# A change to a kernel

A Trainium2 kernel in raw Bass. Each change is traced through the code before it is run; then its result is given, and at the end why.

## The inputs

From the reference program:

~~~python
D_MODEL = 1024
BATCH = 1
SEQ = 128
DEPTH = 2
DEC_BATCH = 1
DEC_SEQ = 256
PAST_LEN = 128
GRID_W = 64
N_MIX = (DEPTH + 1) // 2
N_CONV = DEPTH // 2
MLA_HEADS = 8
MLA_NOPE = 64
MLA_ROPE = 32
MLA_V = 64
Q_LORA = 384
KV_LORA = 256
ROPE_BASE = 10000.0
Q_BLOCK = 128
RET_HEADS = 8
RET_DK = 64
RET_DV = 64
RET_CHUNK = 128
EVEN_SPLITS = (Q_LORA, KV_LORA, MLA_ROPE, RET_HEADS * RET_DK, RET_HEADS * RET_DK,
               RET_HEADS * RET_DV, RET_HEADS * RET_DV)
IN_EVEN = sum(EVEN_SPLITS)
MIX_WIDTH = MLA_HEADS * MLA_V + RET_HEADS * RET_DV
CONV_W = 3
D_FF = 2816
N_EXPERTS = 8
TOP_K = 2
D_FF_EXPERT = 2816
ALPHA = (2.0 * DEPTH) ** 0.25
BETA = (8.0 * DEPTH) ** -0.25
kernel_name = 'hybrid_mla_retention_shortconv_diffusion_step'
~~~

The reference program's inputs, by name, type and shape:

~~~text
x_prompt: float32 [1, 128, 1024]
x_sample: float32 [1, 256, 1024]
c: float32 [1, 1024]
cache_ckv: float32 [1, 1, 128, 256]
cache_kpe: float32 [1, 1, 128, 32]
state_ret_fwd: float32 [1, 1, 8, 64, 64]
state_ret_bwd: float32 [1, 1, 8, 64, 64]
c_ctx: float32 [1024]
w_mod: float32 [2, 1024, 6144]
b_mod: float32 [2, 6144]
ln_g: float32 [2, 2, 1024]
ln_b: float32 [2, 2, 1024]
w_in_mix: float32 [1, 1024, 2720]
q_a_gain: float32 [1, 384]
kv_a_gain: float32 [1, 256]
w_q_b: float32 [1, 384, 768]
w_kv_b: float32 [1, 256, 1024]
ret_decay_fwd: float32 [1, 8]
ret_decay_bwd: float32 [1, 8]
w_out_mix: float32 [1, 1024, 1024]
w_in_conv: float32 [1, 1024, 3072]
conv_w: float32 [1, 3, 1024]
w_out_conv: float32 [1, 1024, 1024]
ffn_gate: float32 [1, 1024, 2816]
ffn_up: float32 [1, 1024, 2816]
ffn_down: float32 [1, 2816, 1024]
router_w: float32 [1, 1024, 8]
router_b: float32 [1, 8]
exp_gate: float32 [1, 8, 1024, 2816]
exp_up: float32 [1, 8, 1024, 2816]
exp_down: float32 [1, 8, 2816, 1024]
~~~

## The kernel

This version passes the check below. Parts that the changes do not touch are left out, as marked.

~~~python
from contextlib import ExitStack
import numpy as np
import concourse.bass as bass
from concourse import mybir
from concourse.bass import ds
F32 = mybir.dt.float32
F32R = mybir.dt.float32r
I32 = mybir.dt.int32
ALU = mybir.AluOpType
ACT = mybir.ActivationFunctionType
AX = mybir.AxisListType.X
P = 128
D = 1024
KD = D // P
TILES = 3
T_ALL = TILES * P
# ... lines 17 to 22 left out
N_EXP = 8
# ... lines 24 to 45 left out
FFN_UNITS = 3 * PAIRS
GATHER_AT = FFN_UNITS - 5
MOD_CHUNKS = [(layer, v, h) for layer in (0, 1) for v in range(6) for h in (0, 1)]
# ... lines 49 to 57 left out
MOD_LAST = [22, 23]
# ... lines 59 to 65 left out
    def add(name, n, key=None):
        at[name if key is None else (name, key)] = len(out)
        out.extend((name, key, i) for i in range(n))
# ... lines 69 to 97 left out
STREAM, AT = _stream()
U_MOE = len(STREAM)
# ... lines 100 to 106 left out
def _constants():
    i = np.arange(P, dtype=np.float32)
    row, col = i[:, None], i[None, :]
# ... lines 110 to 146 left out
def weight_unit(w, n, expert=None):
# ... lines 148 to 151 left out
    def rows(mat, k0):
# ... lines 153 to 170 left out
    if name == "mod":
        layer, v, half = MOD_CHUNKS[key]
# ... lines 173 to 187 left out
def unit_parts(n):
    name, key, _ = STREAM[n] if n < U_MOE else ("moe", None, 0)
# ... lines 190 to 193 left out
def build(nc, t, outs):
    ctx = ExitStack()
    with ctx:
        sems = {}
        def sem(name):
            if name not in sems:
                sems[name] = ctx.enter_context(nc.semaphore(name))
            return sems[name]
        KB = 1024
# ... lines 203 to 212 left out
        def place(name, shape, dtype, where, offset=0):
            return nc.alloc_sbuf_tensor_at(name, shape, dtype, offset=where + offset)
        def own(name, shape, dtype=F32):
            words = int(np.prod(shape[1:]))
            return place(name, shape, dtype, region((words * 4 + 31) // 32 * 32))
# ... lines 218 to 220 left out
        R_X = region(12 * KB)
        X = place("X", [P, TILES, D], F32, R_X)
        R_H, R_G, R_P, R_Y = region(24 * KB), region(24 * KB), region(36 * KB), region(12 * KB)
# ... lines 224 to 236 left out
        small = own("small", [P, 64])
# ... lines 238 to 256 left out
        last_rows = place("last_rows", [P, 2, D], F32, R_H, 0)
        ln_rows = place("ln_rows", [P, 2, D], F32, R_G, 0)
# ... lines 259 to 287 left out
        conv_c = place("conv_c", [P, 2, T_ALL], F32, R_P, 24 * KB)
        zpad = place("zpad", [P, 2, T_ALL + 4], F32, R_P, 27 * KB)
        conv_y = place("conv_y", [P, 2, T_ALL], F32, R_P, 31 * KB)
        hfT = place("hfT", [P, KD, T_ALL], F32, R_P, 0)
        rt = place("rt", [P, 12, TILES, N_EXP], F32, R_P, 24 * KB)
        mix = [place(f"mix_{x}", [P, TILES, HD], F32, R_Y, o * KB) for x, o in (("att", 0), ("ret", 6))]
        Y = place("Y", [P, TILES, D], F32, R_Y)
        mixT = [place(f"mixT_{x}", [P, KD, T_ALL], F32R, R_H, o * KB) for x, o in (("hi", 0), ("lo", 12))]
        kNT = [place("kNT_hi", [P, 4, 4 * P], F32R, R_S), place("kNT_lo", [P, 4, 4 * P], F32R, R_X)]
        mask_c = place("mask_c", [P, 4, P], F32, R_S, 4 * KB)
        y_st = [place(f"y_{x}", [P, 4, PAIR], F32R, R_P, o * KB) for x, o in (("hi", 0), ("lo", 4))]
        y_last = [gT[0][:, 4 * x:4 * x + 4, P:T_ALL] for x in (0, 1)]
        g_rows = place("g_rows", [P, KD, T_ALL], F32, R_G, 12 * KB)[:, 0:4, P:T_ALL]
        g_rows_more = place("g_rows_more", [P, 4, PAIR], F32, R_P, 8 * KB)
# ... lines 302 to 306 left out
        prod_dense = place("prod_dense", [P, 3, WIDE], F32, R_G, 18 * KB)
        prod_exp = place("prod_exp", [P, 2, WIDE], F32, R_S)
        prod_exp_more = place("prod_exp_more", [P, 1, WIDE], F32, R_COND_T, 1536)
# ... lines 310 to 319 stand in the diff
        mv = own("mv", [P, TILES, 4])
        den = own("den", [P, TILES, HEADS])
        mx = own("mx", [P, 2, 2])
        ps = ctx.enter_context(nc.psum_tensor("ps", [P, 8, 512], F32))
# ... lines 324 to 326 left out
        def act_split(act, n, e=None):
# ... lines 328 to 330 left out
            for part, cols in enumerate(unit_parts(n)):
                act.wait_ge(sem(f"raw_landed{n % RAW}_{part}"), val(16 * (n // RAW + 1), 16 * FFN_UNITS // RAW, e))
                nc.scalar.copy(w_hi[:, s, cols], raw[:, n % RAW, cols]).then_inc(sem("w_hi_ready"), 1)
        def dve_split(dve, n, e=None):
            s = n % SPLIT
            for part, cols in enumerate(unit_parts(n)):
# ... lines 337 to 339 left out
        def splitter(one):
            done = [0]
            def upto(n):
                while done[0] < min(n + AHEAD + 1, U_MOE + AHEAD + 1):
# ... lines 344 to 368 stand in the diff
                    one(eng, U_MOE + u + AHEAD, e)
            elif e < N_EXP - 1:
                one(eng, U_MOE + u + AHEAD, e)
        class Weights:
            def __init__(self, pe, n, e=None):
                pe.wait_ge(sem("w_ready"), val(2 * n + 2, 2 * FFN_UNITS, e))
                self.hi, self.lo = w_hi[:, n % SPLIT, :], w_lo[:, n % SPLIT, :]
# ... lines 376 to 385 left out
        def mod_sums(g):
            if g in MOD_MID:
                return proj[:, 2, 0:HD]
            return m4_last[MOD_LAST.index(g)][:, :] if g in MOD_LAST else m4[:, :]
# ... lines 390 to 393 left out
        def _(sp):
            def load(n, e=None):
                for (nk, src), (part, cols) in zip(weight_unit(t, n, e), enumerate(unit_parts(n))):
# ... lines 397 to 400 left out
                    sp.dma_start(dst, src).then_inc(sem(f"raw_landed{n % RAW}_{part}"), 16)
            def rows(at, n, part, src, name="rows_in"):
# ... lines 403 to 418 left out
            for i in range(TILES):
                sp.wait_ge(sem(f"y_ready{i}"), 1)
                dst = outs[0][0] if i == 0 else outs[1][0, (i - 1) * P:i * P, :]
                sp.dma_start(dst, X[:, i, :]).then_inc(sem("y_stored"), 16)
# ... lines 423 to 429 left out
        def _(pool):
            step = [0]
            def chain(ins):
                step[0] += 1
                ins.then_inc(sem("pool_step"), 1)
                pool.wait_ge(sem("pool_step"), step[0])
            def get(dst, src, name):
                pool.dma_start(dst, src).then_inc(sem(name), 16)
# ... lines 438 to 451 left out
            pool.tensor_tensor(small[:, 8:14], small[:, 0:6], cst("mhalf")[:, 0:6], ALU.pow).then_inc(sem("rms_pow"), 1)
# ... lines 453 to 456 left out
            for which, c0 in enumerate((C_RQ, C_RK)):
                for i in range(TILES):
                    pool.wait_ge(sem("ret_proj_in"), TILES * which + i + 1)
                    v = proj[:, i, c0:c0 + HD].rearrange("p (h d) -> p h d", h=HEADS)
                    cs = ret_tab[:, 0, i:i + 1, :].broadcast_to([P, HEADS, DV])
                    sn = ret_tab[:, 1, i:i + 1, :].broadcast_to([P, HEADS, DV])
# ... lines 463 to 467 left out
            get(mask_c[:, :, :], t["masks"].rearrange("p (a n) -> p a n", a=4), "mask_in")
            for d_, name in enumerate(("state_ret_fwd", "state_ret_bwd")):
                get(states[d_][64 * d_:64 * d_ + 64, :, :], t[name][0, 0].rearrange("h d v -> d h v"), "s0_in")
            get(gate_bias_mid[:, :], t["b_mod"][0][2 * D:3 * D].unsqueeze(0).broadcast_to([P, D]), "gbias_in")
            get(X[:, 0, :], t["x_prompt"][0], "x_in")
            get(X[:, 1:3, :], t["x_sample"][0].rearrange("(t p) d -> p t d", p=P), "x_in")
            pool.wait_ge(sem("sctx_ready"), 1)
            for d_ in (0, 1):
                get(outs[4 + d_][0, 0].rearrange("h d v -> d h v"), s_ctx[64 * d_:64 * d_ + 64, :, :], "small_out")
            for i in range(TILES):
                pool.wait_ge(sem("hn_var"), i + 1)
                pool.tensor_tensor(small[:, 24:32], small[:, 16:24], cst("mhalf"), ALU.pow).then_inc(sem("hn_pow"), 1)
            for k in range(4):
                layer, sub = k // 2, k % 2
# ... lines 482 to 496 stand in the diff
                    get(gate_bias[:, :], t["b_mod"][nl][nv * D:(nv + 1) * D].unsqueeze(0).broadcast_to([P, D]), "gbias_in")
                for i in range(TILES):
                    if k == 3 and i == 2:
                        pool.wait_ge(sem("x_ready"), TILES * k + 1)
                        pool.wait_ge(sem("ln_rows_in"), 32 * (k + 1))
                        chain(pool.tensor_tensor(X[:, 0, :], X[:, 0, :], last_rows[:, 0, :], ALU.mult))
                        pool.tensor_tensor(X[:, 0, :], X[:, 0, :], last_rows[:, 1, :], ALU.add).then_inc(sem("y_ready0"), 1)
                    pool.wait_ge(sem("ln_var"), TILES * k + i + 1)
                    pool.tensor_tensor(mv[:, i, 3:4], mv[:, i, 2:3], cst("mhalf")[:, 0:1], ALU.pow).then_inc(sem("ln_pow"), 1)
# ... lines 506 to 512 stand in the diff
                        chain(pool.tensor_tensor(X[:, i, :], X[:, i, :], ln_rows[:, 0, :], ALU.mult))
                        pool.tensor_tensor(X[:, i, :], X[:, i, :], ln_rows[:, 1, :], ALU.add).then_inc(sem("x_full"), 1)
            pool.wait_ge(sem("small_out"), 16 * 4)
        @block.tensor
        def _(pe):
            mm = nc.tensor.matmul
            pending = []
            def mod_products(g):
# ... lines 521 to 525 left out
                for half in (0, 1):
                    w = Weights(pe, AT["mod", g] + half)
                    for k in range(4):
                        kc, cols = 4 * half + k, slice(k * 512, (k + 1) * 512)
                        mm(ps[:, 6, :], st_cond[:, kc, :], w.hi[:, cols], start=kc == 0, stop=False)
                        last = mm(ps[:, 6, :], st_cond[:, kc, :], w.lo[:, cols], start=False, stop=kc == KD - 1)
                    w.used(last)
            def mod_post(g, conds=(0, 1)):
                place_ = MOD_ORDER.index(g)
                pe.wait_ge(sem("m4_ready"), place_ + 1)
                posts = MOD_POSTS[place_]
                if posts >= 1:
                    pe.wait_ge(sem("post_done"), posts)
                if g in GATES:
                    pe.wait_ge(sem("selrow_ready"), 1)
                    pe.wait_ge(sem("m4_lo"), GATES.index(g) + 1)
                    hi, lo = gate_parts(g)
                    for cond in (0, 1):
                        mm(ps[:, 7 - cond, :], selrow[:, cond, :], hi, start=True, stop=False)
                        mm(ps[:, 7 - cond, :], selrow[:, cond, :], lo, start=False,
                           stop=True).then_inc(sem("post_ready"), 1)
                elif MOD_CHUNKS[g][1] % 3 == 2:
                    for cond in conds:
                        if cond:
                            pe.wait_ge(sem("post_done"), posts + 1)
                        mm(ps[:, 7, :], selrow[:, cond, :].bitcast(F32), mod_sums(g),
                           start=True, stop=True).then_inc(sem("post_ready"), 1)
                else:
                    for k in range(4):
                        last = mm(ps[:, 7, 2 * k:2 * k + 2], mod_sums(g)[:, k * P:(k + 1) * P], cst("selcol"),
                                  start=True, stop=True)
                    last.then_inc(sem("post_ready"), 1)
# ... lines 558 to 565 left out
            def turn_x(k, tiles=range(TILES)):
                for i in tiles:
                    if k:
                        pe.wait_ge(sem("x_ready"), TILES * (k - 1) + i + 1)
                    for half in (0, 1):
# ... lines 571 to 574 left out
                        last.then_inc(sem("xT_ready"), 1)
# ... lines 576 to 698 left out
            def scores(m):
# ... lines 700 to 704 left out
                rows, rr = slice(64 * (h % 2), 64 * (h % 2) + 64), slice(32 * (h % 4), 32 * (h % 4) + 32)
# ... lines 706 to 989 left out
            def ready_conv(k):
                if k == 0:
                    pe.wait_ge(sem("by_lo"), KD)
# ... lines 993 to 996 left out
            mod_post(MOD_LAST[0], (0,))
            pe.wait_ge(sem("rtr_in"), 32)
            turn_x(3, (0, 1))
            for i in range(TILES):
# ... lines 1001 to 1003 left out
                for k in range(KD):
                    last = mm(ps[:, 6, i * N_EXP:(i + 1) * N_EXP], hfT[:, k, i * P:(i + 1) * P], rtr_w[:, k, :],
                              start=k == 0, stop=k == KD - 1)
# ... lines 1007 to 1015 left out
            for lag in range(TILES):
                mm(ps[:, 6, lag * N_EXP:TILES * N_EXP], rank_tab[:, 1 if lag else 0, :],
                   rt[:, 0, 0:TILES - lag, :], start=lag == 0, stop=lag == TILES - 1)
# ... lines 1019 to 1025 stand in the diff
                pe.wait_ge(sem("sel_ready"), g + 1)
                for half in (0, 1):
                    cols = slice(half * 512, half * 512 + 512)
# ... lines 1029 to 1033 left out
            def turn_rows(g, bank, rows):
                for half in (0, 1):
                    pe.wait_ge(sem("g_in"), g * 2 + 2)
                    for k in range(4):
                        kc = 4 * half + k
                        last = nc.tensor.transpose(ps[:, bank + half, k * P:(k + 1) * P],
                                                   rows[:, kc // 2, kc % 2 * P:(kc % 2 + 1) * P], ident)
# ... lines 1041 to 1045 left out
            def scatter(q, bank, slot, y, steps):
                if 0 in steps:
                    pe.wait_ge(sem("yst_lo"), q + 1)
                for m in steps:
                    i, half = m // 2, m % 2
                    pe.wait_ge(sem("y_added"), q * 6 + (m + 5))
                    out = ps[:, bank + m % 2, :].rearrange("p (a n) -> p a n", a=2)
                    for x in (0, 1):
# ... lines 1054 to 1072 stand in the diff
                        pe.wait_ge(sem("selT_ready"), g)
                        gather(g, bank)
                        turn_rows(g, bank, g_rows_more)
                        pe.wait_ge(sem("g_hi"), g * 2 + 2)
                        pe.wait_ge(sem("g_lo"), g * 2 + 2)
# ... lines 1078 to 1087 stand in the diff
                            pe.wait_ge(sem("pT_lo"), val(PAIRS + PAIRS, PAIRS, e))
                        else:
                            pe.wait_ge(sem("y_added"), scat0 * 6 + (6 * (tiles if tiles > 1 else 0) + 12))
                        gather(tiles0 + tiles, bank)
                    elif u == GATHER_AT + 2:
                        turn_rows(tiles0 + tiles, bank, g_rows)
                def scatters(phase):
                    if tiles == 1:
# ... lines 1096 to 1115 stand in the diff
        def _(act):
            split = splitter(lambda n: act_split(act, n))
            step = [0]
            def chain(ins):
                step[0] += 1
                ins.then_inc(sem("act_step"), 1)
                act.wait_ge(sem("act_step"), step[0])
# ... lines 1123 to 1129 left out
            def modulate(norm, shift, scale, dst=None):
                for n in range(2 * TILES):
                    i, half = n // 2, n % 2
                    done = 2 * TILES * norm + n
                    cols = slice(i * P, (i + 1) * P)
                    act.wait_ge(sem("xT_ready"), done + 1)
# ... lines 1136 to 1162 left out
            for c, (c0, width) in enumerate(PROJ_CHUNKS[:2]):
# ... lines 1164 to 1169 left out
                if c == 0:
                    act.wait_ge(sem("lsig_in"), 1)
                    nc.scalar.activation(small[:, 48:64], small[:, 32:48], ACT.Exp).then_inc(sem("lsig_exp"), 1)
            act.wait_ge(sem("proj_in"), 2)
            for i in range(TILES):
                for j, (a, b) in enumerate(((C_Q, Q_LORA), (C_KV, KV_LORA))):
                    if i + j:
                        act.wait_ge(sem("rms_ss"), 2 * i + j)
                    nc.scalar.activation(junk[:, 0:b], proj[:, i, a:a + b], ACT.Square,
                                         accum_out=small[:, 16 + 3 * j + i:17 + 3 * j + i]).then_inc(sem("rms_ss"), 1)
# ... lines 1180 to 1192 left out
            for m in range(15):
# ... lines 1194 to 1211 left out
                else:
                    nc.scalar.copy(qNT[0][:, m - 11, :], ps[:, b, 0:T_ALL]).then_inc(sem("mla_in"), 1)
            for k in range(2):
                act.wait_ge(sem("qR_turned"), k + 1)
                nc.scalar.copy(qRT[0][:, k, :], ps[:, 3 + k, 0:T_ALL]).then_inc(sem("qRT_hi"), 1)
# ... lines 1217 to 1281 left out
            def mix_hi(chunks):
                for k in chunks:
                    act.wait_ge(sem("mix_turned"), k + 1)
                    nc.scalar.copy(mixT[0][:, k, :], ps[:, 6 + k % 2, 0:T_ALL]).then_inc(sem("mixT_hi"), 1)
# ... lines 1286 to 1345 left out
            for f in range(4):
                for third in range(3):
                    unit = AT["conv", (f, third)]
                    split(unit)
                    for j in (0, 1):
# ... lines 1351 to 1355 left out
                        if third == 0:
                            if f:
                                act.wait_ge(sem("z_ready"), 2 * (f - 1) + j + 1)
                            nc.scalar.copy(conv_c[:, j, :], ps[:, m % 6, 0:T_ALL]).then_inc(sem("conv_c_in"), 1)
# ... lines 1360 to 1364 left out
            modulations(MOD_LAST)
# ... lines 1366 to 1370 left out
            for n in range(2 * TILES):
                i, q = n // 2, n % 2
                act.wait_ge(sem("Ht_turned"), n + 1)
# ... lines 1374 to 1380 stand in the diff
                    nc.scalar.copy(rows[:, 2 * half:2 * half + 2, :],
                                   ps[:, bank + half, :].rearrange("p (a n) -> p a n", a=2)).then_inc(sem("g_in"), 1)
            def gathered_hi(g, bank, s):
                for half in (0, 1):
                    act.wait_ge(sem("g_turned"), g * 2 + (half + 1))
                    nc.scalar.copy(gT[0][:, 4 * half:4 * half + 4, s * P:(s + 1) * P],
                                   ps[:, bank + half, :].rearrange("p (k n) -> p k n", k=4)).then_inc(sem("g_hi"), 1)
            def selection_in(g, bank, slot):
# ... lines 1389 to 1396 stand in the diff
                    selection_in(tiles0, bank, tiles - 1)
                    for s in range(1, tiles):
                        g = tiles0 + s
                        rows_in(g, bank, g_rows_more)
                        gathered_hi(g, bank, s)
                        selection_in(g, bank, tiles - 1 - s)
                def splits(u):
# ... lines 1404 to 1409 stand in the diff
                        gathered_hi(tiles0 + tiles, bank, 0)
                def stage(phase, u):
                    if tiles == 1 and phase == 0:
                        return
                    act.wait_ge(sem("w_used"), val(expert_unit(u), FFN_UNITS, e))
                    for s in range(tiles):
                        last = phase == 1 and s == tiles - 1
                        if not last:
                            act.wait_ge(sem("y_out"), (scat0 + (1 + phase * tiles + s)) * 6)
                        b = 2 if tiles == 1 else 2 * s
# ... lines 1420 to 1430 stand in the diff
            split = splitter(lambda n: dve_split(dve, n))
            step = [0]
            tt, ts = nc.vector.tensor_tensor, nc.vector.tensor_scalar
            stt = nc.vector.scalar_tensor_tensor
            def chain(ins):
                step[0] += 1
                ins.then_inc(sem("dve_step"), 1)
                dve.wait_ge(sem("dve_step"), step[0])
            def mod_out(g, conds=(0, 1)):
                layer, v, half = MOD_CHUNKS[g]
                posts = MOD_POSTS[MOD_ORDER.index(g)]
                if v % 3 == 2:
# ... lines 1443 to 1446 left out
                    if half == 0:
                        dve.wait_ge(sem("gbias_in"), 16 * (2 * layer + v // 3 + 1))
                    for cond in conds:
                        dve.wait_ge(sem("post_ready"), posts + cond + 1)
                        cols = slice(half * 512, half * 512 + 512)
                        bias = gate_bias_mid if g in MOD_MID else gate_bias_last if g in MOD_LAST else gate_bias
                        bank = 7 - cond if g in GATES else 7
                        tt(gate_bc[:, cond, cols], ps[:, bank, :], bias[:, cols], ALU.add).then_inc(sem("post_done"), 1)
                else:
                    dve.wait_ge(sem("post_ready"), posts + 1)
                    bcol = (cols0[:, R_BMOD:R_BMOD + 48] if layer == 0 else cols1[:, 0:48])
                    b = bcol[:, v * KD + 4 * half:v * KD + 4 * half + 4].unsqueeze(2).broadcast_to([P, 4, 2])
                    src = ps[:, 7, 0:8].rearrange("p (k c) -> p k c", c=2)
                    slot = 4 * layer + 2 * (v // 3) + v % 3
                    stt(mod_col[:, slot, 4 * half:4 * half + 4, :], src, float(v % 3), b, ALU.add, ALU.add).then_inc(sem("post_done"), 1)
# ... lines 1462 to 1471 left out
            def fold(k, posts):
                shift, scale = mod_col[:, 2 * (k + 1), :, :], mod_col[:, 2 * (k + 1) + 1, :, :]
                g, b = (cols1[:, 48 + 32 * v + 8 * k:56 + 32 * v + 8 * k].unsqueeze(2).broadcast_to([P, KD, 2]) for v in (0, 1))
                dve.wait_ge(sem("post_done"), posts)
                tmp = small[:, 16:32].rearrange("p (k c) -> p k c", c=2)
# ... lines 1477 to 1482 stand in the diff
                    part = (slice(None), slice(4 * half, 4 * half + 4), slice(i * P, (i + 1) * P))
                    dve.wait_ge(sem("hT_hi"), 2 * TILES * norm + n + 1)
                    tt(hT[1][part], hf[:, n % 2, :, :], hT[0][part].bitcast(F32), ALU.subtract).then_inc(sem("hT_ready"), 1)
            def layer_norm(k, summed, ready):
# ... lines 1487 to 1491 left out
                def moments(i):
                    if k:
                        dve.wait_ge(sem("x_full"), TILES * (k - 1) + i + 1)
# ... lines 1495 to 1497 left out
                    chain(stt(X[:, i, :], X[:, i, :], alpha, Y[:, i, :], ALU.mult, ALU.add))
                    nc.vector.bn_stats(stats[:, i, 0, :], X[:, i, 0:512])
                    chain(nc.vector.bn_stats(stats[:, i, 1, :], X[:, i, 512:D]))
                    chain(nc.vector.bn_aggr(mv[:, i, 0:2], stats[:, i, :, :].rearrange("p a n -> p (a n)")))
                    ts(mv[:, i, 2:3], mv[:, i, 1:2], LN_EPS, None, ALU.add).then_inc(sem("ln_var"), 1)
                def normalise(i):
                    if k == 3 and i:
                        dve.wait_ge(sem("ln_rows_in"), 32 * (k + 1))
                        chain(stt(X[:, i, :], X[:, i, :], mv[:, i, 0:1], last_rows[:, 0, :], ALU.subtract, ALU.mult))
                        dve.wait_ge(sem("ln_pow"), TILES * k + i + 1)
                        stt(X[:, i, :], X[:, i, :], mv[:, i, 3:4], last_rows[:, 1, :], ALU.mult, ALU.add).then_inc(sem(f"y_ready{i}"), 1)
                        return
                    dve.wait_ge(sem("ln_pow"), TILES * k + i + 1)
                    ts(X[:, i, :], X[:, i, :], mv[:, i, 0:1], mv[:, i, 3:4], ALU.subtract, ALU.mult).then_inc(sem("x_ready"), 1)
# ... lines 1512 to 1527 left out
            for g, (src, o) in enumerate(((cond_hi, 0), (cond_lo, 0), (cond_hi, 8), (cond_lo, 8))):
                nc.vector.tensor_copy(st_cond[:, :, 32 * g:32 * g + 32],
                                      src[:, o:o + 8].bitcast(F32).unsqueeze(2).broadcast_to([P, KD, 32])).then_inc(sem("cond_ready"), 1)
# ... lines 1531 to 1538 left out
            ts(small[:, 32:48], small[:, 32:48], 1.0, None, ALU.mult).then_inc(sem("lsig_in"), 1)
            def log_sigmoid():
# ... lines 1541 to 1552 left out
                stt(lg[:, :], pl, -2.0, lg[:, :], ALU.mult, ALU.add).then_inc(sem("lg_ready"), 1)
# ... lines 1554 to 1562 left out
            ts(small[:, 3:6], small[:, 19:22], 1.0 / KV_LORA, RMS_EPS, ALU.mult, ALU.add).then_inc(sem("rms_ms"), 1)
# ... lines 1564 to 1567 left out
            for i in range(TILES):
                stt(proj[:, i, C_KV:C_KV + KV_LORA], proj[:, i, C_KV:C_KV + KV_LORA], small[:, 11 + i:12 + i],
                    kv_gain[:, :], ALU.mult, ALU.mult)
                ts(proj[:, i, 0:Q_LORA], proj[:, i, 0:Q_LORA], small[:, 8 + i:9 + i], None, ALU.mult).then_inc(sem("ckv_ready"), 1)
# ... lines 1572 to 1580 left out
            nc.vector.tensor_copy(kpe4[:, 3, 1:4, :], kpe4[:, 3, 0:1, :].broadcast_to([P, 3, ROPE])).then_inc(sem("kpe4_ready"), 1)
# ... lines 1582 to 1605 left out
            for m in range(11, 15):
                dve.wait_ge(sem("mla_in"), m + 1)
                tt(qNT[1][:, m - 11, :], ps[:, m % 6, 0:T_ALL], qNT[0][:, m - 11, :].bitcast(F32), ALU.subtract).then_inc(sem("mla_lo"), 1)
            for k in range(2):
                dve.wait_ge(sem("qRT_hi"), k + 1)
                tt(qRT[1][:, k, :], ps[:, 3 + k, 0:T_ALL], qRT[0][:, k, :].bitcast(F32), ALU.subtract).then_inc(sem("qRT_lo"), 1)
# ... lines 1612 to 1614 left out
            def maximum(m):
# ... lines 1616 to 1621 left out
                ts(mx[:, m % 2, 1:2], mx[:, m % 2, 0:1], -ATT_SCALE, None, ALU.mult).then_inc(sem("mx_ready"), 1)
# ... lines 1623 to 1628 left out
            def attended(i):
# ... lines 1630 to 1632 left out
                tt(mix[0][:, i, :].rearrange("p (h d) -> p h d", h=HEADS),
                   ps[:, 6 + i % 2, :].rearrange("p (h d) -> p h d", h=HEADS),
                   den[:, i, :].unsqueeze(2).broadcast_to([P, HEADS, DV]), ALU.mult).then_inc(sem("att_done"), 1)
# ... lines 1636 to 1697 left out
            def head_norm(i):
# ... lines 1699 to 1706 left out
                ts(sm, sm, 1.0 / DV, LN_EPS, ALU.mult, ALU.add).then_inc(sem("hn_var"), 1)
                chain(tt(y, y, heads(proj[:, i, C_RG:C_RG + HD]), ALU.mult))
                dve.wait_ge(sem("hn_pow"), i + 1)
                tt(y, y, small[:, 24:32].unsqueeze(2).broadcast_to([P, HEADS, DV]), ALU.mult).then_inc(sem("mix_ready"), 1)
# ... lines 1711 to 1720 left out
            def mix_lo(chunks):
                for k in chunks:
                    dve.wait_ge(sem("mixT_hi"), k + 1)
                    tt(mixT[1][:, k, :], ps[:, 6 + k % 2, 0:T_ALL], mixT[0][:, k, :].bitcast(F32), ALU.subtract).then_inc(sem("mixT_ready"), 1)
# ... lines 1725 to 1773 left out
            def dense_phase(phase, u):
                if phase == 0:
# ... lines 1776 to 1779 left out
                    dve.wait_ge(sem("x_full"), TILES)
# ... lines 1781 to 1801 left out
            for f in range(4):
                for third in range(3):
                    unit = AT["conv", (f, third)]
                    split(unit)
                    for j in (0, 1):
# ... lines 1807 to 1825 left out
                        elif third == 2:
# ... lines 1827 to 1830 left out
                            tt(conv_y[:, j, :], bank[:, 0:T_ALL], conv_y[:, j, :], ALU.mult).then_inc(sem("by_ready"), 1)
                            dve.wait_ge(sem("by_hi"), k + 1)
                            tt(byT[1][:, k, :], conv_y[:, j, :], byT[0][:, k, :].bitcast(F32), ALU.subtract).then_inc(sem("by_lo"), 1)
# ... lines 1834 to 1836 left out
                    elif n - 1 in MOD_IN_CONV:
# ... lines 1838 to 1841 left out
            for g in MOD_LAST:
                split(AT["mod", g])
                split(AT["mod", g] + 1)
            for u in range(4):
                split(U_OUT1 + u)
# ... lines 1847 to 1852 stand in the diff
            R = lambda j: rt[:, j, :, :]
            per_tile = lambda ap: ap.unsqueeze(2).broadcast_to([P, TILES, N_EXP])
            b8 = lambda ap: ap.unsqueeze(1).broadcast_to([P, TILES, N_EXP])
            dve.wait_ge(sem("rtr_in"), 32)
            chain(tt(R(1), ps[:, 6, 0:24].rearrange("p (i n) -> p i n", i=TILES), b8(rt_bias[:, :]), ALU.add))
            m1, m2, ix = small[:, 32:35], small[:, 36:39], small[:, 40:43]
            def best(logits, top, eq, one):
                chain(nc.vector.tensor_reduce(top, logits, AX, ALU.max))
                chain(tt(eq, logits, per_tile(top), ALU.is_equal))
                chain(tt(eq, eq, b8(cst("rank8")), ALU.mult))
                chain(nc.vector.tensor_reduce(ix, eq, AX, ALU.max))
                chain(tt(one, eq, per_tile(ix), ALU.is_equal))
            best(R(1), m1, R(2), R(3))
            chain(stt(R(4), R(3), -1e30, R(1), ALU.mult, ALU.add))
            best(R(4), m2, R(2), R(5))
            tt(R(0), R(3), R(5), ALU.add).then_inc(sem("chosen"), 1)
            dve.wait_ge(sem("chosen"), 1)
            tt(small[:, 0:TILES], m2, m1, ALU.subtract).then_inc(sem("chosen_max"), 1)
            for n in range(2 * TILES):
                i, q = n // 2, n % 2
# ... lines 1873 to 1910 stand in the diff
                last.then_inc(sem("sel_ready"), 1)
            def gathered_lo(g, bank, s):
                for half in (0, 1):
                    cols = slice(s * P, (s + 1) * P)
                    dve.wait_ge(sem("g_hi"), g * 2 + (half + 1))
                    tt(gT[1][:, 4 * half:4 * half + 4, cols], ps[:, bank + half, :].rearrange("p (k n) -> p k n", k=4),
                       gT[0][:, 4 * half:4 * half + 4, cols].bitcast(F32), ALU.subtract).then_inc(sem("g_lo"), 1)
            def add_scatter(q, bank, column, steps):
                for m in steps:
                    i, half = m // 2, m % 2
                    y = Y[:, i, half * 512:half * 512 + 512]
                    dve.wait_ge(sem("y_added"), q * 6 + (m + 1))
                    dve.wait_ge(sem("y_out"), q * 6 + (m + 1))
# ... lines 1924 to 1945 stand in the diff
                        gathered_lo(tiles0 + tiles, bank, 0)
                def way_back(phase, u):
                    if tiles == 1 and phase == 0:
                        return
                    for s in range(tiles):
                        q = scat0 + (1 + phase * tiles + s)
                        last = phase == 1 and s == tiles - 1
                        y = y_last if last else y_st
                        b = 2 if tiles == 1 else 2 * s
                        dve.wait_ge(sem("yst_hi"), q if tiles > 1 else scat0 + 1)
                        tt(y[1][:, :, :], ps[:, b:b + 2, :].rearrange("p h (a n) -> p (h a) n", a=2),
                           y[0][:, :, :].bitcast(F32), ALU.subtract).then_inc(sem("yst_lo"), 1)
# ... lines 1958 to 1970 stand in the diff
            layer_norm(3, lambda i: Y[:, i, :].rearrange("p (a n) -> p a n", a=2), last_scatter)
_OUTS = [((1, 128, 1024), "float32"), ((1, 256, 1024), "float32"), ((1, 1, 128, 256), "float32"),
         ((1, 1, 128, 32), "float32"), ((1, 1, 8, 64, 64), "float32"), ((1, 1, 8, 64, 64), "float32")]
def kernel(**inputs):
# ... lines 1975 to 1984 left out
    for name, a in arrays.items():
        feed[f"in_{name}"] = a
        t[name] = nc.dram_tensor(f"in_{name}", a.shape, mybir.dt.from_np(a.dtype), kind="ExternalInput").ap()
    outs = [nc.dram_tensor(f"out_{i}", s, mybir.dt.from_np(np.dtype(d)), kind="ExternalOutput").ap()
            for i, (s, d) in enumerate(_OUTS)]
# ... lines 1990 to 1992 left out
~~~

## The check

Each version is built for the chip and then run in the instruction-level simulator with its race detector on. The run must end, and the outputs must be finite and agree with the reference within bounds. A version can fail by a data race, a semaphore race, a deadlock, NaN or inf, wrong values, a read of memory that it has not written, or a refusal by the build. The simulator fills memory that was never written with NaN and refuses most reads of bytes that still belong to an earlier tile.

## Change 1, to the kernel above

~~~diff
--- before.py
+++ after.py
@@ -310,10 +310,11 @@
         sel = place("sel", [P, TILES, P], F32R, R_COND_T)
         ret_s = place("ret_s", [P, 2, 4, P], F32, R_S)
         selT = place("selT", [P, 3, T_ALL], F32R, R_S, 4608)
-        rank_tab = place("rank_tab", [P, 2, P], F32, R_P, 28 * KB)
+        rank_tab = place("rank_tab", [P, 2, P], F32, R_P, 26 * KB)
+        ln_rows_late = place("ln_rows_late", [P, 2, D], F32, R_P, 27 * KB)
         posm = own("posm", [P, TILES, N_EXP + 1])
         comb = own("comb", [P, TILES, N_EXP + 1])
-        counts = own("counts", [P, 3, N_EXP + 1], I32)
+        counts = own("counts", [P, N_EXP], I32)
         rtr_w = own("rtr_w", [P, KD, N_EXP])
         rt_bias = own("rt_bias", [P, N_EXP])
         stats = own("stats", [P, TILES, 2, 6])
@@ -344,25 +345,40 @@
                     one(done[0])
                     done[0] += 1
             return upto
-        def routed(eng, e):
-            return (eng.value_load(counts[0:1, 0, e:e + 1], min_val=0, max_val=T_ALL),
-                    eng.value_load(counts[0:1, 1, e:e + 1], min_val=0, max_val=3 * N_EXP),
-                    eng.value_load(counts[0:1, 2, e:e + 1], min_val=0, max_val=6 * N_EXP))
-        kinds = {"pe": mybir.EngineType.PE, "act": mybir.EngineType.Activation, "dve": mybir.EngineType.DVE}
-        def by_tiles(eng, name, e, count, expert, tiles0, scat0):
-            eng.br_lt(count, P + 1, on_true=f"{name}_one{e}", on_false=f"{name}_more{e}")
-            with nc.body(f"{name}_one{e}", valid_engines=[kinds[name]]):
-                past = eng.mark_branch_hint_location()
-                expert(1, e, tiles0, scat0)
-                eng.br(f"{name}_next{e}").branch_hint(past)
-            with nc.body(f"{name}_more{e}", valid_engines=[kinds[name]]):
-                with eng.If(count > 2 * P):
-                    expert(3, e, tiles0, scat0)
-                with eng.Else():
-                    expert(2, e, tiles0, scat0)
-                eng.nop()
-                eng.br(f"{name}_next{e}")
-            nc.switch_bb(f"{name}_next{e}")
+        class Routed:
+            def __init__(self, eng, kind, name):
+                self.eng, self.kind, self.name = eng, kind, name
+                self.counts = [eng.alloc_register(f"{name}_count{e}") for e in range(N_EXP)]
+                self.behind = [eng.alloc_register(f"{name}_{what}") for what in ("tiles", "scatters")]
+                for e in range(N_EXP):
+                    eng.reg_load(self.counts[e], counts[0:1, e:e + 1])
+                for reg in self.behind:
+                    eng.reg_mov(reg, 0)
+            def so_far(self):
+                return (self.eng.snap(self.behind[0], min_val=0, max_val=3 * N_EXP),
+                        self.eng.snap(self.behind[1], min_val=0, max_val=6 * N_EXP))
+            def add(self, tiles):
+                self.eng.reg_add(self.behind[0], self.behind[0], tiles)
+                self.eng.reg_add(self.behind[1], self.behind[1], (1, 4, 6)[tiles - 1])
+            def by_tiles(self, e, expert):
+                eng, name = self.eng, self.name
+                count, (tiles0, scat0) = self.counts[e], self.so_far()
+                eng.br_lt(count, P + 1, on_true=f"{name}_one{e}", on_false=f"{name}_more{e}")
+                with nc.body(f"{name}_one{e}", valid_engines=[self.kind]):
+                    past = eng.mark_branch_hint_location()
+                    expert(1, e, tiles0, scat0)
+                    self.add(1)
+                    eng.br(f"{name}_next{e}").branch_hint(past)
+                with nc.body(f"{name}_more{e}", valid_engines=[self.kind]):
+                    with eng.If(eng.snap(count, min_val=0, max_val=T_ALL) > 2 * P):
+                        expert(3, e, tiles0, scat0)
+                        self.add(3)
+                    with eng.Else():
+                        expert(2, e, tiles0, scat0)
+                        self.add(2)
+                    eng.nop()
+                    eng.br(f"{name}_next{e}")
+                nc.switch_bb(f"{name}_next{e}")
         def split_in_loop(eng, one, u, e):
             if u + AHEAD < FFN_UNITS:
                 if u:
@@ -482,15 +498,13 @@
                 if k == 0:
                     pool.wait_ge(sem("mix_ready"), TILES)
                 elif k == 3:
-                    pool.wait_ge(sem("x_full"), 3 * TILES)
-                    chain(pool.memset(selT[:, 0, :].bitcast(F32), 0.0))
-                    chain(pool.memset(y_last[0].bitcast(F32), 0.0))
-                    pool.memset(y_last[1].bitcast(F32), 0.0).then_inc(sem("yst_lo"), 1)
                     pool.wait_ge(sem("gathers_done"), 1)
                 else:
                     pool.wait_ge(sem("x_full"), TILES * k)
+                    if k == 2:
+                        pool.wait_ge(sem("by_lo"), KD)
                 for j, name in enumerate(("ln_g", "ln_b")):
-                    get((last_rows if k == 3 else ln_rows)[:, j, :], t[name][layer, sub].unsqueeze(0).broadcast_to([P, D]), "ln_rows_in")
+                    get((ln_rows, ln_rows, ln_rows_late, last_rows)[k][:, j, :], t[name][layer, sub].unsqueeze(0).broadcast_to([P, D]), "ln_rows_in")
                 if k < 2:
                     nl, nv = ((0, 5), (1, 2))[k]
                     pool.wait_ge(sem("post_done"), MOD_POSTS[GATE_PLACE[k] + 2])
@@ -506,7 +520,7 @@
                 if k == 2:
                     get(gate_bias_last[:, :], t["b_mod"][1][5 * D:6 * D].unsqueeze(0).broadcast_to([P, D]), "gbias_in")
                     get(rank_tab[:, :, :], t["ranks"].rearrange("p (a n) -> p a n", a=2), "ranks_in")
-                if k < 3:
+                if k < 2:
                     pool.wait_ge(sem("xT_ready"), 2 * TILES * (k + 2))
                     pool.wait_ge(sem("ln_rows_in"), 32 * (k + 1))
                     for i in range(TILES):
@@ -1019,7 +1033,7 @@
             for j in range(TILES):
                 last = mm(ps[:, 6, 3 * N_EXP:4 * N_EXP], rank_tab[:, 1, :], rt[:, 0, j, :], start=j == 0, stop=j == TILES - 1)
             last.then_inc(sem("ranks_out"), 1)
-            pe.wait_ge(sem("counts_ready"), 1)
+            mod_post(MOD_LAST[0], (1,))
             pe.wait_ge(sem("Ht_hi"), 2 * TILES)
             pe.wait_ge(sem("Ht_lo"), 2 * TILES)
             def gather(g, bank):
@@ -1054,19 +1068,24 @@
                         last = mm(out, selT[:, slot, i * P:(i + 1) * P], y[x][:, 2 * half:2 * half + 2, :],
                                   start=x == 0, stop=x == 1)
                     last.then_inc(sem("y_out"), 1)
-            mod_post(MOD_LAST[0], (1,))
             gather(0, 4)
-            mod_post(MOD_LAST[1])
+            mod_post(MOD_LAST[1], (0,))
             turn_rows(0, 4, g_rows)
+            mod_post(MOD_LAST[1], (1,))
+            pe.wait_ge(sem("counts_ready"), 1)
+            route = Routed(pe, mybir.EngineType.PE, "pe")
             pe.wait_ge(sem("post_done"), MOD_POSTS[-1])
             def expert(tiles, e, tiles0, scat0):
                 bank = 6 if tiles == 3 else 4
                 pe.wait_ge(sem("y_added"), scat0 * 6 + 6)
                 pe.wait_ge(sem("g_hi"), tiles0 * 2 + 2)
                 pe.wait_ge(sem("g_lo"), tiles0 * 2 + 2)
+                if e == 0:
+                    pe.nop().then_inc(sem("y_out"), 6)
                 if tiles > 1:
-                    scatter(scat0, bank, 0, y_last, range(6))
-                    pe.wait_ge(sem("y_added"), scat0 * 6 + 12)
+                    if e:
+                        scatter(scat0, bank, 0, y_last, range(6))
+                        pe.wait_ge(sem("y_added"), scat0 * 6 + 12)
                     turn_selection(bank)
                     for s in range(1, tiles):
                         g = tiles0 + s
@@ -1078,10 +1097,13 @@
                         turn_selection(bank)
                 def between(u):
                     if tiles == 1 and u < 3:
-                        scatter(scat0, bank, 0, y_last, range(2 * u, 2 * u + 2))
+                        if e:
+                            scatter(scat0, bank, 0, y_last, range(2 * u, 2 * u + 2))
                     elif tiles == 1 and u == 4:
                         pe.wait_ge(sem("y_added"), scat0 * 6 + 12)
                         turn_selection(bank)
+                    elif e == N_EXP - 1:
+                        pass
                     elif u == GATHER_AT:
                         pe.wait_ge(sem("selT_ready"), tiles0 + tiles)
                         if tiles == 3:
@@ -1096,20 +1118,16 @@
                         return
                     if phase == 0:
                         pe.wait_ge(sem("selT_ready"), tiles0 + tiles)
-                    else:
+                    elif e < N_EXP - 1:
                         pe.wait_ge(sem("g_hi"), (tiles0 + tiles) * 2 + 2)
                         pe.wait_ge(sem("g_lo"), (tiles0 + tiles) * 2 + 2)
                     for s in range(tiles - phase):
                         scatter(scat0 + (1 + phase * tiles + s), bank, tiles - 1 - s, y_st, range(6))
                 ffn(gT, expert_unit, tiles, e, after_unit=between, after_phase=scatters)
-            count, tiles0, scat0 = routed(pe, 0)
             for e in range(N_EXP):
-                by_tiles(pe, "pe", e, count, expert, tiles0, scat0)
-                if e < N_EXP - 1:
-                    count, tiles0, scat0 = routed(pe, e + 1)
-            total = pe.value_load(counts[0:1, 2, N_EXP:N_EXP + 1], min_val=0, max_val=6 * N_EXP)
+                route.by_tiles(e, expert)
+            total = route.so_far()[1]
             pe.wait_ge(sem("y_added"), total * 6 + 6)
-            pe.wait_ge(sem("g_hi"), 2)
             pe.nop().then_inc(sem("gathers_done"), 1)
             scatter(total, 4, 0, y_last, range(6))
         @block.scalar
@@ -1374,7 +1392,6 @@
                 nc.scalar.copy(H_tok[0][:, i, q * 512:(q + 1) * 512], ps[:, n, :]).then_inc(sem("Ht_hi"), 1)
             act.wait_ge(sem("chosen_max"), 1)
             nc.scalar.activation(small[:, 8:8 + TILES], small[:, 0:TILES], ACT.Exp).then_inc(sem("gate_exp"), 1)
-            act.wait_ge(sem("counts_ready"), 1)
             def rows_in(g, bank, rows):
                 for half in (0, 1):
                     act.wait_ge(sem("g_out"), g * 2 + (half + 1))
@@ -1389,8 +1406,9 @@
                 act.wait_ge(sem("selT_out"), g + 1)
                 nc.scalar.copy(selT[:, slot, :], ps[:, bank, 0:T_ALL]).then_inc(sem("selT_ready"), 1)
             rows_in(0, 4, g_rows)
-            act.wait_ge(sem("x_full"), 3 * TILES)
             gathered_hi(0, 4, 0)
+            act.wait_ge(sem("counts_ready"), 1)
+            route = Routed(act, mybir.EngineType.Activation, "act")
             def expert(tiles, e, tiles0, scat0):
                 bank = 6 if tiles == 3 else 4
                 if tiles > 1:
@@ -1404,6 +1422,8 @@
                     split_in_loop(act, act_split, u, e)
                     if tiles == 1 and u == 5:
                         selection_in(tiles0, bank, 0)
+                    elif e == N_EXP - 1:
+                        pass
                     elif u == GATHER_AT + 1:
                         rows_in(tiles0 + tiles, bank, g_rows)
                     elif u == GATHER_AT + 3:
@@ -1420,11 +1440,8 @@
                         nc.scalar.copy((y_last if last else y_st)[0][:, :, :],
                                        ps[:, b:b + 2, :].rearrange("p h (a n) -> p (h a) n", a=2)).then_inc(sem("yst_hi"), 1)
                 ffn(expert_unit, tiles, e, splits, stage)
-            count, tiles0, scat0 = routed(act, 0)
             for e in range(N_EXP):
-                by_tiles(act, "act", e, count, expert, tiles0, scat0)
-                if e < N_EXP - 1:
-                    count, tiles0, scat0 = routed(act, e + 1)
+                route.by_tiles(e, expert)
                 split_in_loop(act, act_split, FFN_UNITS, e)
         @block.vector
         def _(dve):
@@ -1477,6 +1494,13 @@
                 chain(tt(tmp, scale, b, ALU.mult))
                 chain(tt(shift, shift, tmp, ALU.add))
                 tt(scale, scale, g, ALU.mult).then_inc(sem("folded"), 1)
+            def full_rows(k, i):
+                rows = ln_rows if k < 2 else ln_rows_late
+                dve.wait_ge(sem("xT_ready"), 2 * TILES * (k + 2))
+                dve.wait_ge(sem("ln_rows_in"), 32 * (k + 1))
+                tt(X[:, i, :], X[:, i, :], rows[:, 0, :], ALU.mult).then_inc(sem("x_scaled"), 1)
+                dve.wait_ge(sem("x_scaled"), TILES * (k - 2) + i + 1)
+                tt(X[:, i, :], X[:, i, :], rows[:, 1, :], ALU.add).then_inc(sem("x_full"), 1)
             def input_lo(norm, i):
                 for half in (0, 1):
                     n = 2 * i + half
@@ -1847,6 +1871,7 @@
             layer_norm(2, acc, sums_ready(2, U_OUT1 + 3))
             split(U_MOE)
             mod_out(MOD_LAST[0], (0,))
+            full_rows(2, 0)
             for m in range(6):
                 nc.vector.memset(Y[:, m // 2, (m % 2) * 512:(m % 2) * 512 + 512], 0.0).then_inc(sem("y_added"), 1)
             dve.wait_ge(sem("logits_out"), 1)
@@ -1873,38 +1898,12 @@
                 dve.wait_ge(sem("Ht_hi"), n + 1)
                 tt(H_tok[1][:, i, q * 512:(q + 1) * 512], ps[:, n, :],
                    H_tok[0][:, i, q * 512:(q + 1) * 512].bitcast(F32), ALU.subtract).then_inc(sem("Ht_lo"), 1)
-            dve.wait_ge(sem("gate_exp"), 1)
-            ex, w1 = small[:, 8:11], small[:, 16:19]
-            chain(ts(w1, ex, 1.0, None, ALU.add))
-            chain(nc.vector.reciprocal(w1, w1))
-            chain(tt(ex, ex, w1, ALU.mult))
-            chain(tt(R(3), R(3), per_tile(w1), ALU.mult))
-            chain(tt(R(5), R(5), per_tile(ex), ALU.mult))
-            chain(nc.vector.memset(comb[:, :, 0:1], 0.0))
-            chain(tt(comb[:, :, 1:N_EXP + 1], R(3), R(5), ALU.add))
             dve.wait_ge(sem("ranks_out"), 1)
             chain(nc.vector.memset(posm[:, :, N_EXP:], -1.0))
             pm = posm[:, :, 0:N_EXP]
             chain(stt(pm, ps[:, 6, 0:24].rearrange("p (i n) -> p i n", i=TILES), 1.0, R(0), ALU.add, ALU.mult))
             chain(ts(pm, pm, -1.0, None, ALU.add))
-            cnt, big, huge = (R(j)[:, 0, :] for j in (1, 2, 4))
-            sums = [rt[:, 8 + 2 * j:10 + 2 * j, :, :].rearrange("p r i n -> p r (i n)") for j in (0, 1)]
-            for a in sums:
-                chain(nc.vector.memset(a[:, :, 0:N_EXP + 1], 0.0))
-            chain(nc.vector.tensor_copy(cnt, ps[:, 6, 24:32]))
-            chain(ts(big, cnt, float(P), None, ALU.is_gt))
-            chain(ts(huge, cnt, float(2 * P), None, ALU.is_gt))
-            chain(nc.vector.tensor_copy(counts[:, 0, 0:N_EXP], cnt))
-            ones = sums[0][:, :, N_EXP + 1:2 * N_EXP + 1]
-            for row, (w_big, w_huge) in enumerate(((1.0, 1.0), (3.0, 2.0))):
-                chain(ts(ones[:, row, :], huge, w_huge, 1.0, ALU.mult, ALU.add))
-                chain(stt(ones[:, row, :], big, w_big, ones[:, row, :], ALU.mult, ALU.add))
-            for j, shift in enumerate((1, 2, 4, 8)):
-                a, b = sums[j % 2], sums[1 - j % 2]
-                chain(tt(b[:, :, N_EXP:2 * N_EXP + 1], a[:, :, N_EXP:2 * N_EXP + 1],
-                         a[:, :, N_EXP - shift:2 * N_EXP + 1 - shift], ALU.add))
-            nc.vector.tensor_copy(counts[:, 1:3, :], sums[0][:, :, N_EXP:2 * N_EXP + 1]).then_inc(sem("counts_ready"), 1)
-            dve.wait_ge(sem("counts_ready"), 1)
+            chain(nc.vector.tensor_copy(R(1)[:, 0, :], ps[:, 6, 24:32]))
             def select(g, s, column):
                 for i in range(TILES):
                     last = ts(sel[:, i, :], cst("iota"), float(s * P), posm[:, i, column], ALU.add, ALU.is_equal)
@@ -1924,22 +1923,43 @@
                     stt(y, ps[:, bank + m % 2, :], comb[:, i, column], y, ALU.mult, ALU.add).then_inc(sem("y_added"), 1)
             select(0, 0, slice(0, 1))
             mod_out(MOD_LAST[0], (1,))
+            nc.vector.tensor_copy(counts[:, :], R(1)[:, 0, :]).then_inc(sem("counts_ready"), 1)
+            dve.wait_ge(sem("gate_exp"), 1)
+            ex, w1 = small[:, 8:11], small[:, 16:19]
+            chain(ts(w1, ex, 1.0, None, ALU.add))
+            chain(nc.vector.reciprocal(w1, w1))
+            chain(tt(ex, ex, w1, ALU.mult))
+            chain(tt(R(3), R(3), per_tile(w1), ALU.mult))
+            chain(tt(R(5), R(5), per_tile(ex), ALU.mult))
+            chain(nc.vector.memset(comb[:, :, 0:1], 0.0))
+            chain(tt(comb[:, :, 1:N_EXP + 1], R(3), R(5), ALU.add))
             mod_out(MOD_LAST[1])
             gathered_lo(0, 4, 0)
+            dve.wait_ge(sem("counts_ready"), 1)
+            route = Routed(dve, mybir.EngineType.DVE, "dve")
             def expert(tiles, e, tiles0, scat0):
                 bank = 6 if tiles == 3 else 4
+                if e == 0:
+                    dve.wait_ge(sem("y_out"), 6)
+                    dve.nop().then_inc(sem("y_added"), 6)
+                    dve.nop().then_inc(sem("yst_lo"), 1)
                 if tiles > 1:
-                    add_scatter(scat0, bank, slice(e, e + 1), range(6))
+                    if e:
+                        add_scatter(scat0, bank, slice(e, e + 1), range(6))
                     for s in range(1, tiles):
                         g = tiles0 + s
                         dve.wait_ge(sem("selT_out"), g)
                         select(g, s, slice(e, e + 1))
                         gathered_lo(g, bank, s)
                 def splits(u):
-                    if tiles == 1 and 1 <= u < 4:
+                    if e == 0 and 1 <= u < TILES:
+                        full_rows(2, u)
+                    if e and tiles == 1 and 1 <= u < 4:
                         add_scatter(scat0, bank, slice(e, e + 1), range(2 * u - 2, 2 * u))
                     split_in_loop(dve, dve_split, u, e)
-                    if u == GATHER_AT - 1:
+                    if e == N_EXP - 1:
+                        pass
+                    elif u == GATHER_AT - 1:
                         dve.wait_ge(sem("selT_out"), tiles0 + tiles)
                         select(tiles0 + tiles, 0, slice(e + 1, e + 2))
                     elif u == GATHER_AT + 3:
@@ -1958,13 +1978,10 @@
                         if not last:
                             add_scatter(q, bank, slice(e + 1, e + 2), range(6))
                 ffn(expert_unit, tiles, e, splits, way_back)
-            count, tiles0, scat0 = routed(dve, 0)
             for e in range(N_EXP):
-                by_tiles(dve, "dve", e, count, expert, tiles0, scat0)
-                if e < N_EXP - 1:
-                    count, tiles0, scat0 = routed(dve, e + 1)
+                route.by_tiles(e, expert)
                 split_in_loop(dve, dve_split, FFN_UNITS, e)
-            total = dve.value_load(counts[0:1, 2, N_EXP:N_EXP + 1], min_val=0, max_val=6 * N_EXP)
+            total = route.so_far()[1]
             def last_scatter(i):
                 add_scatter(total, 4, slice(N_EXP, N_EXP + 1), (2 * i, 2 * i + 1))
                 dve.wait_ge(sem("y_added"), total * 6 + (2 * i + 8))
~~~

### Trace

1. Hunks in order.
- Places: `rank_tab` moves to R_P+26 KB; new `ln_rows_late` at R_P+27 KB; `counts` shrinks to `[P, N_EXP]`.
- `Routed` replaces `routed` and `by_tiles`: ten registers per engine, with running tile and scatter totals.
- Pool: k=3 loses its x_full wait, its memsets and its yst_lo increment; k=2 gains `by_lo` and loads late rows; the Pool scale and shift that raises x_full now runs for k<2 only.
- PE: `mod_post(MOD_LAST[0], (1,))` moves up, the MOD_LAST[1] post is split, `counts_ready` is waited for later; e=0 skips its scatter and raises y_out by 6; e=7 skips the next gather.
- Act: waits on counts_ready and x_full move or go; e=7 skips.
- DVE: `full_rows`, count arithmetic removed, comb moved, e=0 nops on y_added and yst_lo.

2. Space. `rank_tab` takes 2·128·4 = 1 KB, 26..27. `ln_rows_late` takes 2·1024·4 = 8 KB, 27..35, inside the 36 KB of R_P. `rt` is 12·3·8·4 = 1152 B from 24 KB, ending before 26. hfT is 0..12, y_st 0..8, g_rows_more starts at 8. No printed tile that is live in the experts reaches 27 KB. The places at lines 259 to 287 are left out, so expert buffers placed there cannot be checked.

3. Do the late rows land on live conv bytes? conv_c is 24..27, zpad 27..30.1, conv_y 31..34. Pool has `pool.wait_ge(sem("by_lo"), KD)` before the get. There are 4·2 = 8 by_lo increments, each on the DVE subtract that reads conv_y after `by_hi`, so Act's read of conv_y is also past. The last zpad and conv_c reads feed conv_y earlier. rank_tab is loaded after the same wait. Can this block? The conv modulations need gbias_in of 48 at most (layer 1, v=2), which Pool loaded at k=1. Pool reaches its ln_var waits once the conv ends. No cycle appears.

4. `full_rows(2, 0)` on DVE: waits xT_ready 24 and ln_rows_in 96. Four turns of six give 24, and PE takes x_ready before each turn but the first, so normalise's write of X is complete and PE's reads are complete. Three pairs of loads give 96; the fourth pair is issued only after gathers_done, so no other load can fill that count. The second instruction waits `x_scaled` i+1, which closes the read-after-write. Does PE need something DVE does later? The third tile's turn is in lines left out, but in the passing order DVE's next wait was logits_out, and only Y memsets stood between; the memsets feed y_added, waited on in the scatters. PE's `mod_post(MOD_LAST[0], (0,))` precedes the turns, and DVE consumes it first.

5. x_full now has two producers. Pool gives 6; DVE gives 7, 8, 9. `moments` of layer 2 waited for 6 before DVE adds any. The last reader, `layer_norm(3)`, waits 7..9. Act's dropped wait protected gT[0] against ln_rows in R_G; k=2 no longer uses ln_rows, and its k=1 readers ended before x_full 6. Closed.

6. PE around the posts. Bank 7 for cond 1 is written after `post_done` posts+1, so DVE's read of cond 0 is complete. The Ht copies use banks 0..5 and the rank sums bank 6, so the earlier position collides with none of them. Then gather(0,4) needs sel_ready 1; DVE reaches select after Ht_lo and ranks_out, both independent of the post. The MOD_LAST[1] cond 0 post waits for DVE's `mod_out(MOD_LAST[0], (1,))`, which follows select. turn_rows waits for g_in 2 from Act, which needs only g_out. Cond 1 follows. DVE's `gathered_lo` waits for g_hi from Act after g_turned. Act no longer waits for counts before that. No ring of waits forms.

7. Counts. `chain(nc.vector.tensor_copy(R(1)[:, 0, :], ps[:, 6, 24:32]))` follows ranks_out; R(1)'s last reader was chained earlier. The integer copy increments counts_ready, and all three engines wait for 1 before `reg_load`. comb's arithmetic waits for gate_exp and is chained; R(3) and R(5) have no writer in between. Removed scratch R(8..11) has no other printed reader.

8. Registers. `so_far` snaps at the start of each `by_tiles`; `add` follows the expert in each of the three arms, so exactly one runs. Increments 1, 4, 6 against scatters: one tile gives 1; two tiles give 1 + 2 + 1 = 4; three give 1 + 3 + 2 = 6. `total` is snapped after the loop. Stale use would need a snap kept across an add; none is.

9. Do the e=0 nops run ahead of engine work? PE waits y_added 6 (six memsets complete), then g_hi and g_lo, then adds 6 to y_out. DVE waits y_out 6 and only then adds 6 to y_added, giving 12, so sequencer-only nops cannot overtake the memsets. The PSUM page warns that a nop does not signal completion of earlier engine work, but here nothing relies on it for that. yst_lo becomes 1; the first real scatter, q=1, waits for 2, from the nop plus the real subtract. With one tile, u=4 waits y_added 12: present. For q=1, step 0 waits 6+5 = 11: present. Act's first `stage` with two tiles waits y_out 6: present. y_last and selT slot 0, no longer cleared, are not read by an opening scatter before being written, because e=0 skips that scatter.

10. With tiles>1 at e=0, `turn_selection(bank)` skips y_added 12. Bank 4's earlier readers ended by g_hi and g_lo 2; banks 6 and 7 were finished by counts_ready and `post_done` MOD_POSTS[-1]. Closed.

11. e=7: PE, Act and DVE all skip the same steps, in the same position of their chains, and one-tile selection branches precede the skip. Phase 1 scatters drop the g_hi wait, but no gather occupies the bank; scatter still waits yst_lo and y_added. At the end y_added total·6+6 is waited; every gather fed a g_hi wait earlier, so gathers_done releases R_H safely. For three tiles the final scatter in banks 4 and 5 waits yst_lo total+1, which is the last read of those banks.

12. Middle trip, e=3 with scat0 = 3 and one tile: scatter q=3 waits yst_lo 4 (nop plus three) and y_added 23 upwards; y_added stands at 24 after three scatters counting the nop. Consistent. Final column N_EXP takes expert 7's weight in comb.

13. Weighing: no printed line gives a fault. The riskiest access is `full_rows(2, 1)` and `(2, 2)` reading `ln_rows_late` while expert 0 already runs, since the places at lines 259 to 287 are unseen; every printed tile that is live in the experts keeps clear of 27..35 KB, and the load is closed by `pool.wait_ge(sem("by_lo"), KD)`. The forecast is a pass, with the residual risk a data race there.

Verdict before the run: it passes the check (chance of passing: 75 in 100).

### Result

The version passed the check. It also gave the right result on a Trainium2 chip.

## Why change 1 passed

A near version deadlocked:

~~~text
DeadlockException: Deadlock detected!
simulate(): machine quiescent with 43 timeline(s) still parked — deadlock:
  core 0 I-1843: parked on SemWait { wait: SyncWait { sync_type: semaphore, id: 145, ant_name: Some("gathers_done"), wait_mode: sem_ge_imm, wait_value: Some(1), wait_reg: None }, receive_overhead_ns: 8 }
  core 0 I-34744: parked on SemWait { wait: SyncWait { sync_type: semaphore, id: 114, ant_name: Some("w_used"), wait_mode: sem_ge_imm, wait_value: Some(120), wait_reg: None }, receive_overhead_ns: 4 }
[cut]
~~~

From that version to this one:

~~~diff
--- before.py
+++ after.py
@@ -1499,5 +1499,6 @@
                 dve.wait_ge(sem("xT_ready"), 2 * TILES * (k + 2))
                 dve.wait_ge(sem("ln_rows_in"), 32 * (k + 1))
-                chain(tt(X[:, i, :], X[:, i, :], rows[:, 0, :], ALU.mult))
+                tt(X[:, i, :], X[:, i, :], rows[:, 0, :], ALU.mult).then_inc(sem("x_scaled"), 1)
+                dve.wait_ge(sem("x_scaled"), TILES * (k - 2) + i + 1)
                 tt(X[:, i, :], X[:, i, :], rows[:, 1, :], ALU.add).then_inc(sem("x_full"), 1)
             def input_lo(norm, i):
~~~

The easiest place to break was `full_rows` called from `splits` under `if e == 0 and 1 <= u < TILES`. `by_tiles` traces the expert three times (one, three, two tiles), and one arm runs. `chain` bakes the builder's count into its wait: `step[0] += 1`, then `dve.wait_ge(sem("dve_step"), step[0])`. Steps counted in an arm that is skipped never arrive at run time.

The near version had `chain(tt(...))` there, so each arm added two steps. The three-tile arm's first wait already includes two increments of the one-tile arm, and the two-tile arm's includes four absent ones; had the one-tile arm run, the first later chained wait, in `layer_norm(3)`, would be four short. The message shows waits on `gathers_done` (1) and `w_used` (120), which fit a Vector engine stopped inside the experts, likely in a larger arm. It does not print the wait on `dve_step`, and the arm taken is not printed.

Here the wait is `TILES * (k - 2) + i + 1`: 2 and 3 for tiles 1 and 2 in every arm, on `x_scaled`, which only this helper raises. The rule, from the code: a wait value inside alternative arms must match the increments that actually execute.

The trace in hindsight. The forecast was right. Step 4 decided it, saying `x_scaled` i+1 "closes the read-after-write"; it never noted that the value is the same in all three arms, nor that `chain`'s build-time count would not be. Step 8 saw "exactly one runs" but applied it only to the registers.

One number is off: step 3's zpad "27..30.1"; 2·388·4 = 3104 bytes ends it at about 30.03 KB, with conv_y still at 31. The other counts recomputed hold.

Steps 2 and 13 rest on the unprinted places at lines 259 to 287, step 4 on an unprinted third turn, step 5 on gT's unprinted place. The pass settles those doubts for the simulator's inputs; the chip run gave the right result.

To carry over. When a helper moves into code traced once per branch arm, check that its semaphore wait values do not come from a builder-side counter that also counts the arms not taken.
